# A change to a kernel

A Trainium2 kernel in Tile. Each change is traced through the code before it is run; then its result is given, and at the end why.

## The inputs

From the reference program:

~~~python
D_MODEL = 1024
BATCH = 1
SEQ = 512
DEPTH = 2
CHUNK = 64
N_A_LAYERS = DEPTH // 2
N_B_LAYERS = DEPTH - N_A_LAYERS
GMLP_BLOCK = 128
GMLP_WIDTH = D_MODEL
GMLP_GROUPS = 8
GMLP_GROUP_DIM = GMLP_WIDTH // GMLP_GROUPS
N_HEADS = 16
HEAD_DIM = D_MODEL // N_HEADS
LEFT_CHUNKS = 8
BAND = (LEFT_CHUNKS + 1) * CHUNK
PAD = LEFT_CHUNKS * CHUNK
REL_CLIP = 128
REL_SIZE = 2 * REL_CLIP + 1
D_FF = ((8 * D_MODEL // 3 + 127) // 128) * 128
CONV_WIDTH = 3
EPS = 1e-6
NEG_INF = -1e30
DEPTH_2 = 1
HEAD_DIM_2 = 64
FOX_HEADS = D_MODEL // 2 // HEAD_DIM_2
RWKV_HEADS = D_MODEL // 2 // HEAD_DIM_2
FOX_WIDTH = FOX_HEADS * HEAD_DIM_2
RWKV_WIDTH = RWKV_HEADS * HEAD_DIM_2
D_MIX = FOX_WIDTH + RWKV_WIDTH
Q_BLOCK = 128
RMS_EPS = 1e-6
LNX_EPS = 64e-5
DECAY_LORA = max(32, int(round(1.8 * D_MODEL ** 0.5 / 32)) * 32)
ICLR_LORA = max(32, int(round(1.8 * D_MODEL ** 0.5 / 32)) * 32)
GATE_LORA = max(32, int(round(0.6 * D_MODEL ** 0.8 / 32)) * 32)
FOX_COLS = sum(FOX_SPLITS)
def setup_inputs(seed=0):
    out = dict(first_inputs(seed))
    for name, value in second_inputs(seed + 1).items():
        if name != "x":
            out[name + "_2"] = value
    return out
def setup_inputs(seed=0):
    import zlib
    import numpy as np
    out = dict(_drawn_inputs(seed))
    spreads = {}
    factors = {'kv_norm_g': 3.061,
     'b_norm_g': 5.455,
     'norm1_g_2': 3.347,
     'fox_qn_g_2': 7.299,
     'fox_kn_g_2': 8.0,
     'fox_on_g_2': 18.885,
     'rw_decay_up_2': 8.0,
     'rw_a0_2': 3.077,
     'rw_iclr_up_2': 3.083,
     'rw_lnx_g_2': 21.804,
     'rw_lnx_b_2': 24.329,
     'final_g_2': 7.917,
     'norm2_g_2': 3.243}
    for name, (base, spread) in spreads.items():
        noise = np.random.default_rng([zlib.crc32(name.encode()), seed]).standard_normal(out[name].shape)
        drawn = base * np.exp(spread * noise) if base else spread * noise
        out[name] = __import__('jax').numpy.asarray(drawn.astype(out[name].dtype))
    for name, factor in factors.items():
        out[name] = (out[name] * factor).astype(out[name].dtype)
    return out
~~~

## The kernel

This version passes the check below. Parts that the changes do not touch are left out, as marked.

~~~python
# ... lines 1 to 4 stand in the diff
F32 = mybir.dt.float32
F32R = mybir.dt.float32r
BF16 = mybir.dt.bfloat16
I32 = mybir.dt.int32
AF = mybir.ActivationFunctionType
ALU = mybir.AluOpType
AX = mybir.AxisListType
PSUM = bass.MemoryType.PSUM
DRAM = bass.MemoryType.DRAM
S = 512
D = 1024
KD = D // 128
NT = S // 128
DFF = 2816
NEG = -1e30
class Builder:
    def __init__(self, tc, a, out):
        self.tc, self.nc, self.a, self.out = tc, tc.nc, a, out
        self.dbg = {}
        self.wsz = 2048
        self.rawb = 2
    def mark(self, name):
        pass
    def pool(self, **kw):
        if kw.get("space") is not DRAM:
            kw["reuse_waits"] = "tile"
        return self.tc.tile_pool(**kw)
    def t(self, name="t"):
        return self.tmp.tile([128, S], F32, name=name, tag="t")
    def op(self, dt=F32R, name="op"):
        return self.ops.tile([128, S], dt, name=name, tag="op")
    def split(self, src, name="sp", pool=None):
        nc = self.nc
        pool = pool or self.ops
        hi, lo = (pool.tile([128, S], F32R, name=name + x, tag="op") for x in "hl")
        nc.scalar.copy(hi, src)
        nc.vector.tensor_sub(lo, src, hi)
        return hi, lo
    def split_scaled(self, src, col, name="sg"):
        nc = self.nc
        hi, lo = self.op(name=name + "h"), self.op(name=name + "l")
        nc.scalar.activation(hi, src, AF.Copy, scale=col)
        nc.vector.scalar_tensor_tensor(lo, src, col, hi, op0=ALU.mult, op1=ALU.subtract)
        return hi, lo
    def weights(self, w, k0, nk, c0, cn, gain=None):
        nc = self.nc
        raw = self.wp.tile([128, self.wsz], F32, name="wraw", tag="wraw", bufs=self.rawb)
        hi = self.wp.tile([128, self.wsz], F32R, name="whi", tag="whi")
        lo = self.wp.tile([128, self.wsz], F32R, name="wlo", tag="wlo")
        n = nk * cn
        r3, h3, l3 = (x[:, :n].rearrange("p (k n) -> p k n", k=nk) for x in (raw, hi, lo))
        nc.sync.dma_start(r3, w[k0 * 128:(k0 + nk) * 128, c0:c0 + cn].rearrange("(k p) n -> p k n", p=128))
        if gain is None:
            nc.scalar.copy(hi[:, :n], raw[:, :n])
            nc.vector.tensor_sub(lo[:, :n], raw[:, :n], hi[:, :n])
        else:
            for k in range(nk):
                g = self.col(gain, k0 + k)
                nc.scalar.activation(h3[:, k], r3[:, k], AF.Copy, scale=g)
                nc.vector.scalar_tensor_tensor(l3[:, k], r3[:, k], g, h3[:, k], op0=ALU.mult, op1=ALU.subtract)
        return [(h3[:, k], l3[:, k]) for k in range(nk)]
    def ksplit(self, n, cn):
        out, k = [], 0
        while k < n:
            c = min(self.wsz // cn, n - k)
            out.append((k, c))
            k += c
        return out
    def dense(self, w, krow0, xs, c0, cn, evac, gw=512, gain=None):
        nc = self.nc
        nk = len(xs)
        g0 = 0
        while g0 < cn:
            gn = min(gw, cn - g0)
            nm = -(-gn // 128)
            ps = [self.ps.tile([128, S], F32, name="mm", tag="mm") for _ in range(nm)]
            for (k0, kn) in self.ksplit(nk, gn):
                wt = self.weights(w, krow0 + k0, kn, c0 + g0, gn, gain)
                for m in range(nm):
                    mc = min(128, gn - m * 128)
                    for k in range(kn):
                        wh, wl = wt[k]
                        xh, xl = xs[k0 + k]
                        cols = slice(m * 128, m * 128 + mc)
                        first, last = (k0 + k == 0), (k0 + k == nk - 1)
# ... lines 90 to 92 left out
                    if k0 + kn == nk:
                        evac(g0 // 128 + m, ps[m])
            g0 += gn
    def dense_tok(self, w, xs, c0, evac, gain=None):
        nc = self.nc
        nk = len(xs)
        ps = [self.ps.tile([128, 512], F32, name="mm", tag="mm") for _ in range(NT)]
        for (k0, kn) in self.ksplit(nk, 512):
            wt = self.weights(w, k0, kn, c0, 512, gain)
            for t in range(NT):
                tt = slice(t * 128, t * 128 + 128)
                for k in range(kn):
                    wh, wl = wt[k]
                    xh, xl = xs[k0 + k]
                    first, last = (k0 + k == 0), (k0 + k == nk - 1)
# ... lines 108 to 110 left out
                if k0 + kn == nk:
                    evac(t, ps[t])
# ... lines 113 to 128 left out
        ps = self.ps.tile([128, S], F32, name="rs", tag="rs", bufs=1)
        nc.tensor.matmul(ps, self.ones, acc, start=True, stop=True)
# ... lines 131 to 142 left out
    def residual(self, m, ps):
        nc = self.nc
        nc.vector.tensor_add(self.hT[m], ps, self.hT[m])
        self.sumsq(self.hT[m], self.acc, m == 0)
    def residual2(self, m, ps):
        self.residual(m, ps)
        self.sumsq2(m)
    def sumsq2(self, m):
# ... lines 151 to 154 left out
        nc.scalar.activation(sq, self.hT[m], AF.Square, scale=self.col("final_norm_g", m))
# ... lines 156 to 162 left out
    def setup(self, keep):
# ... lines 164 to 168 left out
        nc.gpsimd.affine_select(ident, ident, pattern=[[1, 128]], base=0, channel_multiplier=-1,
                                compare_op=ALU.is_equal, fill=0.0)
# ... lines 171 to 175 left out
        ps = self.ps.tile([128, S], F32, name="rp", tag="mm")
# ... lines 177 to 179 left out
    def params(self):
# ... lines 181 to 185 left out
        for n in ("a_norm_g", "a_v_norm_g", "kv_norm_g", "b_norm_g", "f_norm_g", "final_norm_g",
# ... lines 187 to 193 left out
        ps = self.ps.tile([128, S], F32, name="rp", tag="mm")
# ... lines 195 to 212 left out
        ps = self.ps.tile([128, S], F32, name="rp", tag="mm")
# ... lines 214 to 233 left out
    def col(self, n, k):
        r, _ = self.cols[n]
        return self.colt[:, r + k:r + k + 1]
    def x_dma(self, h):
        x = self.a["x"].rearrange("b s d -> (b s) d")
        v = [self.op(F32, "xin") for _ in range(NT)]
# ... lines 240 to 242 left out
    def load_x(self):
# ... lines 244 to 247 left out
        for m in range(KD):
# ... lines 249 to 253 left out
            self.xs0.append(self.split_scaled(ps, self.gain0[:, m:m + 1]))
            nc.scalar.copy(self.hT[m], ps)
    def gmlp(self):
# ... lines 257 to 264 left out
        v = [[None, None] for _ in range(NT)]
        vss = self.keep_rstd.tile([128, 2 * NT], F32, name="vss", tag="vss")
        for h in range(2):
            def ev(t, ps, h=h):
                v[t][h] = self.op(F32, "v")
                nc.scalar.activation(v[t][h], ps, AF.Gelu_apprx_tanh, scale=rcol[:, t:t + 1])
                j = self.t("jk")
                nc.vector.scalar_tensor_tensor(j, v[t][h], 1.0, v[t][h], op0=ALU.mult, op1=ALU.mult,
                                               accum_out=vss[:, 2 * t + h:2 * t + h + 1])
            self.dense_tok(w_in, xs, 1024 + 512 * h, ev)
# ... lines 275 to 295 left out
        def ev_u(m, ps):
# ... lines 297 to 305 left out
            nc.vector.scalar_tensor_tensor(s.rearrange("p (n i) -> p n i", n=NT),
                                           p2.rearrange("p (n i) -> p n i", n=NT), self.col("a_v_norm_g", m),
# ... lines 308 to 310 left out
            ys[m] = self.split(s, "y")
        self.dense(w_in, 0, xs, 0, 1024, ev_u)
        self.new_acc()
        self.dense(w_out, 0, ys, 0, 1024, self.residual)
# ... lines 315 to 325 left out
    def ffn(self, l):
# ... lines 327 to 332 left out
        def conv(r, ps):
# ... lines 334 to 337 left out
            nc.scalar.activation(y, y0, AF.Identity, scale=c(2), bias=c(3))
# ... lines 339 to 341 left out
        for h in range(2):
            acts = [None] * 11
            for m0, mn in ((0, 4), (4, 4), (8, 3)):
# ... lines 345 to 347 left out
                def ev_gate(m, ps):
# ... lines 349 to 351 left out
                    acts[m0 + m] = self.split(g, "ac")
                c0 = (h * 11 + m0) * 128
                self.dense(w_in, 0, xs, c0, mn * 128, ev_up)
                self.dense(w_in, 0, xs, DFF + c0, mn * 128, ev_gate)
# ... lines 356 to 359 left out
            else:
                self.new_acc()
                ev_dn = self.residual2 if l else self.residual
            self.dense(w_dn, h * 11, acts, 0, 1024, ev_dn)
    def rel_bias(self):
# ... lines 365 to 367 left out
        rev = self.t("rev")[:16, :384]
        nc.vector.memset(rev, 0.0)
        nc.vector.tensor_scalar(rev[:, 128:383], rb[:, 1:256][:, ::-1], rb[:, 256:257], None, op0=ALU.subtract)
        scr = self.dram.tile([16, 384], F32, name="relscr")
        nc.scalar.dma_start(scr, rev)
        sk = self.relsk = self.dram.tile([16, 128 * 512 + 512], F32, name="relsk")
        pitch = 128 * 512 + 512
        for m in range(8):
            nc.scalar.dma_start(
                bass.AP(tensor=sk.tensor, offset=sk.offset + 2 * m * pitch, ap=[[513, 128], [pitch, 2], [1, 383]]),
                bass.AP(tensor=scr.tensor, offset=scr.offset + 2 * m * 384, ap=[[0, 128], [384, 2], [1, 383]]))
    def rel_tile(self, m):
        nc, sk = self.nc, self.relsk
        pitch = 128 * 512 + 512
        T = self.misc.tile([128, 2, 256], F32, name="relT", tag="relT", bufs=2)
        nc.sync.dma_start(T, bass.AP(tensor=sk.tensor, offset=sk.offset + 2 * m * pitch + 127,
                                     ap=[[512, 128], [pitch, 2], [1, 256]]))
        nc.gpsimd.memset(T[0:64, :, 192:256], NEG)
        return T
    def attn_v(self):
        self.mark("attn_v")
        nc = self.nc
        self.xa = [self.split(self.hT[k]) for k in range(KD)]
        rstd = self.arstd = self.rstd_from(self.acc)
        rcol = self.rstd_cols(rstd)
        v = self.v = [[None, None] for _ in range(NT)]
        for h in range(2):
            def ev_v(t, ps, h=h):
                v[t][h] = self.op(F32, "v")
                nc.scalar.activation(v[t][h], ps, AF.Copy, scale=rcol[:, t:t + 1])
            self.dense_tok(self.a["w_kv"], self.xa, 1024 + 512 * h, ev_v, gain="kv_norm_g")
    def attn_qko(self):
        self.mark("attn_qk")
        tc, nc, a = self.tc, self.nc, self.a
# ... lines 402 to 426 stand in the diff
            if i == 0:
                T[m] = self.rel_tile(m)
            pS = self.ps2.tile([128, S], F32, name="pS", tag="pS")[:, :n * W].rearrange("p (j w) -> p j w", j=n)
            for x, j in enumerate(js):
                for y in range(2):
                    nc.tensor.matmul(pS[:, x], Q[m][j][y][:, i * 128:(i + 1) * 128], K[m][j][:, :W], start=y == 0, stop=y == 1)
            nc.vector.tensor_add(pS[:, :, W - b:], pS[:, :, W - b:], T[m][:, js[0]:js[0] + n, 256 - b:])
            st = self.misc.tile([128, 3, 2], F32, name="st", tag="st", bufs=8)
            nc.vector.tensor_reduce(st[:, 0, :n], pS, axis=AX.X, op=ALU.max, negate=True)
# ... lines 436 to 446 stand in the diff
                for k in range(i + 1):
                    c = slice(x * W + k * 128, x * W + k * 128 + 128)
                    nc.tensor.transpose(pT[:, c], P[:, x, k * 128:(k + 1) * 128], self.ident)
            t = self.t("PT")
            nc.scalar.copy(t[:, :len(js) * W], pT[:, :len(js) * W])
            for x, j in enumerate(js):
                PT[m, i, j] = t[:, x * W:x * W + W]
        def values(m, i):
            if i == 0:
                pO[m] = self.ps2.tile([128, S], F32, name="pO", tag="pO", bufs=1)
            for k in range(i + 1):
                for j in range(2):
                    c = (m % 4) * 128 + 64 * j
# ... lines 460 to 466 stand in the diff
            nc.tensor.matmul(ps, w[1], x[0], start=False, stop=k == KD - 1)
        def column(wt, m, evac):
# ... lines 469 to 481 stand in the diff
                    yield from column(k, m, ev_k)
                    if m % 2 and g < 3:
                        nk = wk(g + 1)
                    yield from column(q, m, ev_q)
                if g < 3:
                    nq = wq(g + 1)
# ... lines 488 to 527 stand in the diff
        self.sc = self.keep.tile([128, KD], F32, name="silc")
        r, k = self.cols["c_2"]
        nc.scalar.activation(self.sc, self.colt[:, r:r + k], AF.Silu)
    def ada_part(self, i):
        nc = self.nc
        w = self.a["ada_w_2"][0]
        acc = self.ada.tile([128, 512], F32, name="adaacc", tag="acc", bufs=1)
        for k in range(KD):
            t = self.ada.tile([128, 512], F32, name="adaw", tag="w", bufs=3)
            nc.sync.dma_start(t, w[k * 128:(k + 1) * 128, i * 512:(i + 1) * 512])
            if k == 0:
                nc.scalar.activation(acc, t, AF.Copy, scale=self.sc[:, 0:1])
            else:
                nc.scalar.activation(t, t, AF.Copy, scale=self.sc[:, k:k + 1])
                nc.gpsimd.tensor_add(acc, acc, t)
        ps = self.ps.tile([128, S], F32, name="adaT", tag="mm")
        for j in range(4):
            nc.tensor.transpose(ps[:, j * 128:(j + 1) * 128], acc[:, j * 128:(j + 1) * 128], self.ident)
        nc.vector.reduce_sum(self.mod[:, 4 * i:4 * i + 4], ps.rearrange("p (j k) -> p j k", j=4), axis=AX.X)
        r, _ = self.cols["ada_b_2"]
        nc.vector.tensor_add(self.mod[:, 4 * i:4 * i + 4], self.mod[:, 4 * i:4 * i + 4],
                             self.colt[:, r + 4 * i:r + 4 * i + 4])
    def gains(self, n, j):
        g = self.keep.tile([128, KD], F32, name=f"gain{j}")
        r, k = self.cols[n]
        self.nc.vector.scalar_tensor_tensor(g, self.mod[:, 8 * j:8 * j + 8], 1.0, self.colt[:, r:r + k],
                                            op0=ALU.add, op1=ALU.mult)
        return g
    RW0 = 2072
    E05 = 0.6065306597126334
    def final_norm1(self):
        self.mark("final_norm1")
        nc = self.nc
        e = 1e-6
        y, s1, n1, n2, r, s2, n3, n4 = (self.t(n) for n in ("rr", "s1", "n1", "n2", "r", "s2", "n3", "n4"))
# ... lines 563 to 569 left out
        f, _ = self.cols["final_norm_g"]
# ... lines 571 to 573 left out
        for k in range(KD):
            t = self.t("nm")
            nc.vector.scalar_tensor_tensor(t, self.hT[k], G[:, k:k + 1], y, op0=ALU.mult, op1=ALU.mult)
            hi, lo = self.op(name="nmh"), self.op(name="nml")
            nc.scalar.activation(hi, t, AF.Identity, bias=sh[:, k:k + 1])
            nc.vector.scalar_tensor_tensor(lo, t, sh[:, k:k + 1], hi, op0=ALU.add, op1=ALU.subtract)
            out.append((hi, lo))
        nc.vector.tensor_scalar(s2, p1, 1.0 / D, e, op0=ALU.mult, op1=ALU.add)
        self.newton_rsqrt(s2, r, n3, n4)
        for k in range(KD):
            nc.vector.scalar_tensor_tensor(self.hT[k], self.hT[k], self.col("final_norm_g", k), r,
                                           op0=ALU.mult, op1=ALU.mult)
        return out
    def consts2(self, pool):
# ... lines 588 to 597 left out
        nc.gpsimd.affine_select(self.mS, self.mS, pattern=[[1, 128]], base=0, channel_multiplier=-1,
                                compare_op=ALU.is_gt, fill=0.0)
        self.mSI = pool.tile([128, 3, 128], F32, name="mSI")
        nc.gpsimd.memset(self.mSI, 1.0)
        for i in range(2):
            nc.gpsimd.affine_select(self.mSI[:, i], self.mSI[:, i], pattern=[[1, 128]], base=0, channel_multiplier=-1,
                                    compare_op=ALU.is_ge, fill=0.0)
# ... lines 605 to 607 left out
        nc.gpsimd.affine_select(self.cmask, self.cmask, pattern=[[-1, 128]], base=0, channel_multiplier=1,
                                compare_op=ALU.is_ge, fill=NEG)
# ... lines 610 to 620 left out
        ps = self.ps.tile([128, S], F32, name="hs", tag=tag, bufs=2)
        self.nc.tensor.matmul(ps, self.blk, src, start=True, stop=True)
        return ps
    def mixed(self, i, ps, dst, n=128):
        nc = self.nc
        r, _ = self.cols["rw_mu_2"]
        nc.scalar.activation(dst[:n], ps[:n], AF.Copy, scale=self.cols2[:n, i:i + 1])
        nc.vector.scalar_tensor_tensor(dst[:n, 1:], ps[:n, :S - 1], self.colt[:n, r + i:r + i + 1], dst[:n, 1:],
                                       op0=ALU.mult, op1=ALU.add)
    def zdense(self, cols, evac):
        nc = self.nc
        w = self.a["w_in_2"][0].rearrange("(k p) n -> p k n", p=128)
        n = sum(c for _, c in cols)
        raw, hi, lo = (self.zw.tile([128, KD, 128], F32 if i == 0 else F32R, name=x, tag=x, bufs=2)
                       for i, x in enumerate(("zraw", "zhi", "zlo")))
        o = 0
        for c0, c in cols:
            nc.sync.dma_start(raw[:, :, o:o + c], w[:, :, c0:c0 + c])
            o += c
        nc.scalar.copy(hi[:, :, :n], raw[:, :, :n])
        nc.vector.tensor_sub(lo[:, :, :n], raw[:, :, :n], hi[:, :, :n])
        ps = self.ps.tile([128, S], F32, name="mm", tag="mm", bufs=2)
        for k in range(KD):
            xh, xl = self.xs[k]
            nc.tensor.matmul(ps[:n], hi[:, k, :n], xh, start=k == 0, stop=False)
            nc.tensor.matmul(ps[:n], hi[:, k, :n], xl, start=False, stop=False)
            nc.tensor.matmul(ps[:n], lo[:, k, :n], xh, start=False, stop=k == KD - 1)
        evac(ps)
    def rwkv_lora(self, R):
# ... lines 650 to 659 left out
        def ev(ps):
            wa = R.tile([128, S], F32, name="wa", tag="k")
            self.mixed(12, ps, wa)
            nc.scalar.activation(self.twd[0:64], wa[0:64], AF.Tanh)
            nc.scalar.copy(self.tad[64:128], wa[64:128])
# ... lines 665 to 673 left out
        self.zdense(((self.RW0 + 1536, 128),), ev)
        self.zdense(((self.RW0 + 1664, 128),), ev0)
        self.zdense(((self.RW0 + 1792, 32), (2048, 24)), ev1)
    def rwkv_pair(self, m, R):
        self.mark(f"rwkv_pair{m}")
        nc = self.nc
        sl = slice(m * 128, m * 128 + 128)
        col = lambda n: self.col(n, m)
        T = lambda n, b=1: R.tile([128, S], F32, name=n, tag=n, bufs=b)
# ... lines 683 to 685 left out
        ps = self.ps.tile([128, S], F32, name="lw", tag="rk", bufs=2)
        nc.tensor.matmul(ps, self.dup[:, sl], self.twd, start=True, stop=True)
        s = T("s", 2)
        nc.scalar.activation(s, ps, AF.Sigmoid, bias=col("rw_w0_2"))
        ps = self.ps.tile([128, S], F32, name="la", tag="rk", bufs=2)
        nc.tensor.matmul(ps, self.dup[:, sl], self.tad, start=True, stop=True)
        ah = T("ah", 2)
        nc.scalar.activation(ah, ps, AF.Sigmoid, bias=col("rw_a0_2"))
# ... lines 694 to 700 left out
        nc.scalar.activation(F, F, AF.Exp, scale=-self.E05)
# ... lines 702 to 704 left out
        nc.scalar.activation(Em, cs, AF.Exp, scale=self.E05)
        nc.scalar.activation(cs, cs, AF.Exp, scale=-self.E05)
        nc.scalar.activation(s, s, AF.Exp, scale=-self.E05)
# ... lines 708 to 711 left out
        nc.scalar.activation(kk, k, AF.Copy, scale=col("rw_k_k_2"))
# ... lines 713 to 727 left out
        for c in range(NT):
            cc = slice(c * 128, c * 128 + 128)
# ... lines 730 to 735 left out
        nc.scalar.activation(kn, ah, AF.Identity, scale=col("rw_k_a_2"), bias=self.cols2[:, 16 + m:17 + m])
# ... lines 737 to 743 left out
        nc.vector.scalar_tensor_tensor(rk, r, col("rw_r_k_2"), kn, op0=ALU.mult, op1=ALU.mult)
# ... lines 745 to 749 left out
    def solve(self, pool):
# ... lines 751 to 765 left out
        for o, src in ((0, X), (1, L)):
            for b in range(4):
                bb = slice(32 * b, 32 * b + 32)
                (nc.sync if b % 2 else nc.scalar).dma_start(self.xdr[:, bb, o, bb], src[bb])
    def rwkv_step_setup(self, W):
# ... lines 771 to 784 left out
        self.P = z("P", [128, 128], 4)
    def rwkv_unit(self, c, p, W):
# ... lines 787 to 789 left out
        cc = slice(c * 128, c * 128 + 128)
# ... lines 791 to 796 left out
        for j in range(2):
            r = slice(64 * j, 64 * j + 64)
            nc.sync.dma_start(pad[r, j], self.fd[p, c, r, 2:4])
        xx = W.tile([128, 2, 2, 128], F32, name="xx", tag="xx", bufs=2)
        h = slice(2 * p, 2 * p + 2)
# ... lines 802 to 809 left out
        nc.scalar.copy(Z, pz)
# ... lines 811 to 814 left out
        nc.scalar.copy(tm, pt)
# ... lines 816 to 825 left out
        for j in range(2):
# ... lines 827 to 832 left out
            G.append(g)
# ... lines 834 to 837 left out
        nc.scalar.copy(Z2, pz)
# ... lines 839 to 843 left out
        P = self.P[p]
# ... lines 845 to 847 left out
        if c:
            nc.tensor.matmul(pr, AT, P, start=False, stop=True)
        nc.scalar.copy(diag(Rp), pr.rearrange("p (j d) -> p j d", j=2))
# ... lines 851 to 860 left out
        py = bank("py", 1)[:, 0]
        if c:
            nc.tensor.matmul(py, P, RT, start=True, stop=False)
        for j in range(2):
            r = slice(64 * j, 64 * j + 64)
            nc.tensor.matmul(py[r], V[:, r], G[j][:, 1], start=c == 0, stop=False)
            nc.tensor.matmul(py[r], U[:, r], G[j][:, 0], start=False, stop=True)
        nc.scalar.copy(self.YT[p][:, cc], py)
        if c < NT - 1:
            if c == 0:
                nc.vector.scalar_tensor_tensor(P, pp, f, self.blk, op0=ALU.mult, op1=ALU.mult)
            else:
                nc.vector.tensor_add(P, pp, P)
                nc.vector.scalar_tensor_tensor(P, P, f, self.blk, op0=ALU.mult, op1=ALU.mult)
    def rwkv_out(self, m, W):
# ... lines 876 to 878 left out
        T = lambda n: W.tile([128, S], F32, name=n, tag=n, bufs=1)
# ... lines 880 to 888 left out
        nc.vector.scalar_tensor_tensor(d, d, self.col("rw_lnx_g_2", m), sv, op0=ALU.mult, op1=ALU.add)
        pg = self.ps.tile([128, S], F32, name="pgate", tag="rk", bufs=2)
        sl = slice(m * 128, m * 128 + 128)
        nc.tensor.matmul(pg, self.gup[0][:, sl], self.sgd[0], start=True, stop=False)
        nc.tensor.matmul(pg, self.gup[1][:32, sl], self.sgd[1][:32], start=False, stop=True)
        nc.vector.scalar_tensor_tensor(yt, d, self.col("rw_lnx_b_2", m), pg, op0=ALU.add, op1=ALU.mult)
        self.ys[4 + m] = yt
    def fox_gates(self, ps, R):
        nc, a = self.nc, self.a
        fb = self.z2.tile([128, 1], F32, name="fb")
        r = slice(32, 40)
# ... lines 900 to 906 left out
        nc.scalar.activation(e[r], e[r], AF.Exp, scale=-1.0)
        nc.scalar.activation(e[r], e[r], AF.Ln, bias=1.0)
        nc.vector.scalar_tensor_tensor(x[r], x[r], 0.0, e[r], op0=ALU.min, op1=ALU.subtract)
# ... lines 910 to 920 left out
    def fox_pair(self, m):
# ... lines 922 to 924 left out
        T = lambda n, b=1: self.fox.tile([128, S], F32, name=n, tag=n, bufs=b)
# ... lines 926 to 929 left out
        for i in range(2):
# ... lines 931 to 933 left out
            mix.append(t)
        def shift_mix(z, g, ps):
            d = T("d")
            nc.scalar.copy(z, ps)
# ... lines 938 to 941 left out
        def normed(z, dst, gcol):
# ... lines 943 to 947 left out
            for j in range(2):
                r = slice(64 * j, 64 * j + 64)
# ... lines 950 to 952 left out
        normed(zk, ka, self.col("fox_kn_g_2", m))
        self.zdense(((128 * m, 128),), lambda ps: nc.scalar.copy(zq, ps))
# ... lines 955 to 960 left out
        nc.scalar.copy(vn, pv)
# ... lines 962 to 964 left out
        for i in range(NT):
            W = (i + 1) * 128
            pO = self.ps.tile([128, 2, 128], F32, name="pO", tag="pO", bufs=1)
            st = self.z2.tile([128, 3, 2], F32, name="st", tag="st", bufs=8)
            for j in range(2):
# ... lines 970 to 972 left out
                nc.vector.tensor_reduce(st[:, 0, j:j + 1], pS[:, :W], axis=AX.X, op=ALU.max, negate=True)
                P = T("P", 2)
                nc.scalar.activation(P[:, :W], pS[:, :W], AF.Exp, bias=st[:, 0, j:j + 1], accum_out=st[:, 1, j:j + 1])
                pT = self.ps.tile([128, S], F32, name="pT", tag="pT", bufs=1)
                for k in range(i + 1):
                    nc.tensor.transpose(pT[:, k * 128:(k + 1) * 128], P[:, k * 128:(k + 1) * 128], self.ident)
                PT = T("PT", 2)
                nc.scalar.copy(PT[:, :W], pT[:, :W])
                for k in range(i + 1):
                    nc.tensor.matmul(pO[:, j], PT[:, k * 128:(k + 1) * 128], vn[:, k * 128:(k + 1) * 128],
                                     start=k == 0, stop=k == i)
            nc.vector.reciprocal(st[:, 2], st[:, 1])
            nc.vector.tensor_mul(ot[:, i], pO.rearrange("p a (b d) -> p (a b) d", b=2)[:, 0:4:3, :],
                                 st[:, 2, :, None].to_broadcast([128, 2, 64]))
# ... lines 987 to 998 left out
        nc.vector.scalar_tensor_tensor(y, pt, self.col("fox_on_g_2", m), sg, op0=ALU.mult, op1=ALU.mult)
    def mixing(self):
# ... lines 1001 to 1019 left out
        right = lambda n, b=1: rs.enter_context(self.pool(name=n, bufs=b, side=self.RIGHT))
        self.yy = right("yy")
        zs = ExitStack()
        zright = lambda n, b=1: zs.enter_context(self.pool(name=n, bufs=b, side=self.RIGHT))
        self.zw, self.z2, self.fox = zright("zw"), zright("z2"), zright("fox")
        self.ps = zs.enter_context(self.pool(name="zps", bufs=1, space=PSUM))
# ... lines 1026 to 1049 left out
        self.wsz = 1024
        with ExitStack() as ms:
# ... lines 1052 to 1054 left out
            with self.pool(name="xo", bufs=1) as xo, self.pool(name="mp", bufs=1) as self.mp, \
# ... lines 1056 to 1059 left out
                with self.pool(name="owp", bufs=2) as self.wp, self.pool(name="ysp", bufs=16) as ysp, \
# ... lines 1061 to 1064 left out
                    self.ys = [self.split(y, "ys", ysp) for y in self.ys]
# ... lines 1066 to 1068 left out
                    nc.scalar.copy(lg[:64], self.pr[:64])
                rs.close()
                self.xp = pool("xp", side=self.RIGHT)
                self.xt = [[self.xp.tile([128, D], F32R, name=f"xt{t}{c}") for c in "hl"] for t in range(NT)]
                self.mj = pool("mj", side=self.RIGHT)
# ... lines 1074 to 1083 left out
    def mix_out(self):
# ... lines 1085 to 1091 left out
        def ev(m, ps):
            nc.vector.scalar_tensor_tensor(self.hT[m], ps, self.mod[:, 16 + m:17 + m], self.hT[m], op0=ALU.mult, op1=ALU.add)
            if m == 0:
                nc.scalar.activation(self.acc, self.hT[m], AF.Square)
            else:
                sq = self.t("sq")
                nc.scalar.activation(sq, self.hT[m], AF.Square)
                (nc.vector if m == KD - 1 else nc.gpsimd).tensor_add(self.acc, self.acc, sq)
                router(m - 1)
            if m < 4:
                for i in (2 * m, 2 * m + 1):
                    if i < self.NER:
                        self.early[(i // 3, i % 3)] = self.piece(i // 3, i % 3, nc.scalar)
        self.dense(self.a["w_out_2"][0], 0, self.ys, 0, 1024, ev, gw=256)
# ... lines 1106 to 1110 left out
    def moe_consts(self):
        nc = self.nc
        M = self.mo
# ... lines 1114 to 1118 left out
        nc.gpsimd.affine_select(tr, tr, pattern=[[1, 128]], base=0, channel_multiplier=-1,
                                compare_op=ALU.is_gt, fill=0.0)
# ... lines 1121 to 1136 left out
        nc.vector.tensor_scalar(self.keyc[:, 1], self.keyc[:, 0], float(self.NSTAT), 0.0, op0=ALU.subtract, op1=ALU.min)
# ... lines 1138 to 1143 left out
        self.units = []
        for n, w in ((self.ONES, 1), (self.PAIRS, 2), (self.FOURS, 4)):
            r = sum(len(u) for u in self.units)
            self.units += [list(range(r + i, r + i + w)) for i in range(0, n, w)]
        nu = len(self.units)
        self.idx = M.tile([128, 64], I32, name="idx")
        self.wt = M.tile([128, nu], F32, name="wt")
# ... lines 1151 to 1187 left out
    def moe_prep(self, lg):
        self.mark("moe_prep")
        nc, a = self.nc, self.a
        Q = self.mq
# ... lines 1192 to 1197 left out
        rc = Q.tile([128, 5, NT], F32, name="rc")
        nc.vector.tensor_scalar(rc[:, 0], pn, 1.0 / D, 1e-6, op0=ALU.mult, op1=ALU.add)
        self.newton_rsqrt(rc[:, 0], rc[:, 1], rc[:, 2], rc[:, 3])
        z, sc, sel = (Q.tile([128, NT, 64], F32, name=n) for n in ("z", "sc", "sel"))
# ... lines 1202 to 1205 left out
        m8 = Q.tile([128, NT, 8, 8], F32, name="m8")
        gs, g8, gm = (Q.tile([128, NT, 8], F32, name=n) for n in ("gs", "g8", "gm"))
# ... lines 1208 to 1218 left out
        nc.vector.tensor_scalar(gm, gm, 1e30, None, op0=ALU.subtract)
# ... lines 1220 to 1228 left out
        maskb = Q.tile([128, NT, 64], BF16, name="maskb")
# ... lines 1230 to 1235 left out
        posu = Q.tile([128, NT, 64], F32, name="posu")
# ... lines 1237 to 1239 left out
        for t in range(NT):
            hn = Q.tile([128, D], F32, name="hn", tag="hn", bufs=4)
            for h in range(2):
# ... lines 1243 to 1246 left out
                c = slice(h * 512, (h + 1) * 512)
                nc.scalar.activation(hn[:, c], ph, AF.Copy, scale=rc[:, 1, t:t + 1])
                nc.gpsimd.tensor_add(hn[:, c], hn[:, c], self.shb[:, c])
            nc.scalar.copy(self.xt[t][0], hn)
# ... lines 1251 to 1254 left out
        ws = Q.tile([128, 2, NT], F32, name="ws")
# ... lines 1256 to 1260 left out
        nc.scalar.copy(vals[:, :, :n, 1], wts[:, :, :n])
        nc.vector.tensor_sub(vals[:, :, :n, 2], wts[:, :, :n], vals[:, :, :n, 1])
        for b in range(n // 2):
            r = slice(2 * b, 2 * b + 2)
            self.slots(oh[b], vals[:, :, r], 2, 128, self.idx[:, r], self.wt[:, r])
# ... lines 1266 to 1274 left out
        key = Q.tile([64, 66], F32, name="key")
        nc.vector.tensor_copy(key[:, 65:66], pc[:64, 64:65])
        nc.vector.scalar_tensor_tensor(key[:, 0:65], pc[:64], 64.0, self.keyc[:64, 0], op0=ALU.mult, op1=ALU.subtract)
        rank = Q.tile([64, 1], F32, name="rank")
        perm = Q.tile([64, 64], F32, name="perm")
# ... lines 1280 to 1283 left out
        nc.scalar.copy(mT[:64], pm[:64])
        nc.scalar.copy(wT[:64], pw[:64])
# ... lines 1286 to 1295 left out
        nc.scalar.copy(vals[:, :, n:, 1], pw[:, :, n:])
        nc.vector.tensor_sub(vals[:, :, n:, 2], pw[:, :, n:], vals[:, :, n:, 1])
        for t in range(NT):
            xr = Q.tile([128, D], F32, name="xr", tag="hn", bufs=4)
            for h in range(2):
# ... lines 1301 to 1303 left out
                nc.scalar.copy(xr[:, h * 512:(h + 1) * 512], ph)
            nc.sync.dma_start(self.racc[0][t * 128:(t + 1) * 128], xr)
    def overflow_list(self):
        nc = self.nc
        M = self.mx
# ... lines 1309 to 1319 left out
        col = M.tile([128, 3], F32, name="ovcol", bufs=1)
        d = self.my.tile([128, 3, 128], F32, name="ovd", tag="y", bufs=3)
        bc = lambda t: t[:, None, :].to_broadcast([128, 4, 64])
        for i, src in enumerate((bc(self.eid[:, 0]), bc(self.slot[:, 0:64]), self.thr)):
            nc.vector.scalar_tensor_tensor(v, c, self.pcol, src, op0=ALU.is_equal, op1=ALU.mult, accum_out=col[:, i:i + 1])
            nc.vector.tensor_scalar(d[:, i], self.ident, col[:, i:i + 1], None, op0=ALU.mult)
# ... lines 1326 to 1331 left out
    def overflow(self):
        self.mark("overflow")
        tc, nc = self.tc, self.nc
        M = self.mo
        why = "made on the chip from counts: within these bounds by construction"
        load = lambda ap, hi: nc.values_load(ap, min_val=0, max_val=hi, skip_runtime_bounds_check_because=why)
        n = load(self.novf[0:1, 0:1], 127)
        with tc.For_i(0, n, 1) as i:
# ... lines 1340 to 1342 left out
            nc.vector.tensor_scalar(p4, self.pos[:, :, bass.ds(r, 1)], self.ovoff[:, bass.ds(i, 1)], None, op0=ALU.subtract)
# ... lines 1344 to 1346 left out
            wt = M.tile([128, 1], F32, name="ovwt")
            oh = self.onehot(p4, 1, 128)
            self.slots(oh, v4, 1, 128, idx, wt)
            job = dict(wt=wt, caps=[(0, 128, idx)], c0=0, parts=[(0, 128)], whole=False, down=False)
            job["raw"] = [[self.piece(bass.ds(e, 1), i) for i in range(3)]]
# ... lines 1352 to 1365 left out
    def slots(self, oh, vals, n, w, idx, wt):
# ... lines 1367 to 1373 left out
        if u == 1:
            sv = self.xp.tile([128, 2, 2], F32, name="svt", tag="svt", bufs=2)
            nc.vector.tensor_copy(sv[:, :n], pt[:, :n, 1:3])
            nc.vector.tensor_add(wt, sv[:, :n, 0], sv[:, :n, 1])
# ... lines 1378 to 1385 left out
        nc.vector.reduce_sum(wt, sv[:, :, :u], axis=AX.XY)
    def batch_slots(self, b):
        rs = self.units[2 * b] + self.units[2 * b + 1]
        n, r = len(rs), slice(rs[0], rs[-1] + 1)
        u = slice(2 * b, 2 * b + 2)
        oh = self.oh[b] = self.onehot(self.pos[:, :, r], n, 256 // n)
        self.slots(oh, self.vals[:, :, r], n, 256 // n, self.idx[:, r], self.wt[:, u])
    def raw(self):
        return self.er.tile([128, 2048], F32, name="er", tag="er")
    def piece(self, e, i, eng=None):
        nc, a = self.nc, self.a
        eng = eng or nc.sync
        if e is None:
# ... lines 1399 to 1403 left out
        if i < 2:
            r = self.raw().rearrange("p (k n) -> p k n", k=4)
            for w, c in ((wg, 0), (wu, 256)):
                eng.dma_start(r[:, :, c:c + 256], at(w, slice(i * 512, i * 512 + 512)).rearrange("(k p) n -> p k n", p=128))
        else:
            r = self.raw().rearrange("p (k n) -> p k n", k=2)
            eng.dma_start(r, at(wd, slice(0, 256)).rearrange("(k p) n -> p k n", p=128))
        return r
    def wsplit(self, r, pool_lo=False):
        nc = self.nc
        hi = self.eh.tile([128, 512], F32R, name="eh", tag="eh")
        lo = self.eh.tile([128, 512], F32R, name="el", tag="el")
        nc.scalar.copy(hi, r)
        if pool_lo:
            nc.gpsimd.tensor_sub(lo, r, hi)
        else:
            nc.vector.tensor_sub(lo, r, hi)
        return hi, lo
    def split_gu(self, job):
        job["gu"] = [[] for _ in job["raw"]]
        for k in range(KD):
            for gu, raw in zip(job["gu"], job["raw"]):
                gu.append(self.wsplit(raw[k // 4][:, k % 4]))
    def split_down(self, job):
        job["dn"] = [[] for _ in job["raw"]]
        for h in range(2):
            for k in range(2):
                for dn, raw in zip(job["dn"], job["raw"]):
                    dn.append(self.wsplit(raw[2][:, k, h * 512:h * 512 + 512]))
    def rows(self, rhs, h, whole):
# ... lines 1434 to 1436 left out
        if not whole:
            x.append(self.my.tile([128, 4, 256], F32R, name="xl", tag="xl", bufs=3))
        for q in range(2):
            for i in range(len(x)):
# ... lines 1441 to 1448 left out
                if i == 0:
                    nc.scalar.copy(dst, px[:, :, :n])
# ... lines 1451 to 1453 left out
    def gate_up(self, job):
# ... lines 1455 to 1457 left out
        for k in range(KD):
            x = [x[:, k % 4] for x in job["xs"][k // 4]]
            for i, (x, w) in enumerate(((x[0], None),) if whole else ((x[0], 0), (x[0], 1), (x[1], 0))):
                for j, (b, n) in enumerate(job["parts"]):
                    c = job["c0"] + b
                    nc.tensor.matmul(pg[b:b + n], x[:, c:c + n],
                                     job["raw"][j][k // 4][:, k % 4] if whole else job["gu"][j][k][w],
# ... lines 1465 to 1467 left out
        if job["wt"] is None:
            nc.vector.tensor_mul(sg, pg[:, 256:512], sg)
        else:
            nc.vector.scalar_tensor_tensor(sg, pg[:, 256:512], job["wt"], sg, op0=ALU.mult, op1=ALU.mult)
    def hidden(self, job):
# ... lines 1473 to 1476 left out
        if job["down"]:
            h = self.mj.tile([128, 2, 128], F32, name="hh", tag="hh", bufs=2)
            nc.scalar.copy(h, ph)
            job["h"] = [h]
        else:
            hh, hl = job["h"] = [self.mj.tile([128, 2, 128], F32R, name="h" + n, tag="h" + n, bufs=2) for n in "hl"]
            nc.scalar.copy(hh, ph)
            nc.vector.tensor_sub(hl, ph, hh)
    def down(self, job):
# ... lines 1486 to 1489 left out
        for h in range(2):
            c = slice(h * 512, h * 512 + 512)
            py = self.psy.tile([128, 512], F32, name="py", tag="py")
            for k in range(2):
                for i, (x, w) in enumerate(((hs[0], None),) if whole else ((hs[0], 0), (hs[0], 1), (hs[1], 0))):
                    for j, (b, n) in enumerate(job["parts"]):
                        nc.tensor.matmul(py[b:b + n], x[:, k, b:b + n],
                                         job["raw"][j][2][:, k, c] if whole else job["dn"][j][2 * h + k][w],
# ... lines 1498 to 1509 left out
    def moe(self):
# ... lines 1511 to 1515 left out
        nu = len(self.units)
        first = dict(S=0, P=self.ONES // 2, Q=(self.ONES + self.PAIRS // 2) // 2)
        order = []
        for b in self.ORDER.split():
# ... lines 1520 to 1524 left out
        def start(n):
# ... lines 1526 to 1528 left out
            if isinstance(u, str):
# ... lines 1530 to 1532 left out
                jobs[u] = dict(wt=None, caps=[(0, 128, self.tid[:, t:t + 1])], parts=[(0, 128)], c0=128 * (t % 2), raw=self.shw, whole=False, down=True)
# ... lines 1534 to 1537 left out
            rs = self.units[u]
            w = 128 // len(rs)
            es = []
            for r in rs:
                if r < self.NSTAT:
                    es.append(r)
                else:
                    e = nc.values_load(self.eidi[0:1, r:r + 1], engines=[mybir.EngineType.SP], min_val=0,
                                       max_val=self.NE - 1, skip_runtime_bounds_check_because=why)
                    es.append(bass.ds(e, 1))
            raw = [[None] * 3 for _ in rs]
            whole = len(rs) > 1 or u < self.WHOLE
            for i in range(3):
                for j, e in enumerate(es):
                    raw[j][i] = self.early[(rs[j], i)] if (rs[j], i) in self.early else self.piece(e, i)
            jobs[u] = dict(whole=whole, down=whole, wt=self.wt[:, u:u + 1], c0=128 * (u % 2), raw=raw,
                           parts=[(w * j, w) for j in range(len(rs))], caps=[(w * j, caps[r], self.idx[:, r:r + 1]) for j, r in enumerate(rs)])
        def gather(n, h):
# ... lines 1556 to 1563 left out
            xs[n] = xs.get(n, []) + [self.rows(rhs, h, jobs[u]["whole"])]
# ... lines 1565 to 1591 left out
        for t in range(NT):
            if t % 2 == 0:
                r = self.raw()
            self.sum1.append(r[:, t % 2 * D:(t % 2 + 1) * D])
# ... lines 1596 to 1600 left out
    def finish(self):
        self.mark("finish")
        nc = self.nc
        self.fgb = self.raw()[:, :D]
        nc.sync.dma_start(self.fgb, self.a["final_g_2"][None, :].to_broadcast([128, D]))
        out = self.out.rearrange("b s d -> (b s) d")
        for t in range(NT):
            r = self.raw()[:, :D]
            j = self.my.tile([128, D], F32, name="rj", tag="y", bufs=3)
            rows = slice(t * 128, t * 128 + 128)
            (nc.sync if t % 2 == 0 else nc.scalar).dma_start(r, self.racc[0][rows])
            nc.vector.tensor_add(r, r, self.sum1[t])
            st = self.mj.tile([128, 4], F32, name="fst", tag="fst", bufs=4)
            nc.scalar.activation(j, r, AF.Square, accum_out=st[:, 0:1])
            nc.vector.tensor_scalar(st[:, 0:1], st[:, 0:1], 1.0 / D, 1e-6, op0=ALU.mult, op1=ALU.add)
            self.newton_rsqrt(st[:, 0:1], st[:, 1:2], st[:, 2:3], st[:, 3:4])
            nc.vector.scalar_tensor_tensor(r, r, st[:, 1:2], self.fgb, op0=ALU.mult, op1=ALU.mult)
            nc.sync.dma_start(out[rows], r)
    def build(self, only=None):
# ... lines 1620 to 1626 left out
        self.hpg = self.pool(name="hp", bufs=1, side=self.RIGHT)
        self.hp = self.hpg.__enter__()
        self.hT = [self.hp.tile([128, S], F32, name=f"hT{m}") for m in range(KD)]
        self.rstg = self.pool(name="rst", bufs=2, side=self.RIGHT)
        self.keep_rstd = self.rstg.__enter__()
        with self.pool(name="wp", bufs=2) as self.wp, self.pool(name="ops", bufs=38) as self.ops, \
                self.pool(name="tmp", bufs=9) as self.tmp, self.pool(name="ada", bufs=1) as self.ada:
            with self.pool(name="ps", bufs=5, space=PSUM) as self.ps:
                self.setup(keep)
                if only is None or "first" in only:
# ... lines 1637 to 1643 left out
            if only is None or "first" in only:
# ... lines 1645 to 1650 left out
            with self.pool(name="ps", bufs=5, space=PSUM) as self.ps:
                if only is None or "first" in only:
# ... lines 1653 to 1673 left out
def kernel(**inputs):
    import numpy as np
    import concourse.bacc as bacc
    from concourse.bass_utils import run_bass_kernel_spmd
# ... lines 1678 to 1688 left out
~~~

## The check

Each version is built for the chip and then run in the instruction-level simulator with its race detector on. The run must end, and the outputs must be finite and agree with the reference within bounds. A version can fail by a data race, a semaphore race, a deadlock, NaN or inf, wrong values, a read of memory that it has not written, or a refusal by the build. The simulator fills memory that was never written with NaN and refuses most reads of bytes that still belong to an earlier tile. Tile gives a tile its slot at its first write; tiles of one tag take their slots in the order in which the code first writes them, while other ready work may be reordered; a deadlock over slots is found when the kernel is built. The race detector takes semaphore waits and drains, with what follows from them, as order. Queue order serves between TensorE's matmuls and transposes, except in the row-tile case below; on another engine it does not order a compute instruction's write after an earlier compute instruction's read, whatever the distance. It also counts as data races, when nothing orders them, two engines on one PSUM bank and 32-partition quadrant, reads included; two matmuls from different row tiles of one tiling mode into one bank and quadrant; and two Pool instructions in which different Q7 cores both read or both write the same 16 partitions, the cores being counted from each operand's start partition. A wait on an engine's compute instruction covers its earlier compute instructions. Most reads of SBUF or PSUM bytes last written under another tensor's name are refused, padding included.

## Change 1, to the kernel above

~~~diff
--- before.py
+++ after.py
@@ -1,4 +1,5 @@
 from contextlib import ExitStack
+import collections
 import concourse.bass as bass
 import concourse.tile as tile
 from concourse import mybir
@@ -402,25 +403,54 @@
         rstd = self.arstd
         os_ = [None] * KD
         K, Q, T, PT, pO = {}, {}, {}, {}, {}
+        side = collections.deque()
+        def flush(n=1000):
+            while side and n:
+                side.popleft()[1]()
+                n -= 1
+        def need(tag):
+            while any(t == tag for t, _ in side):
+                flush(1)
+        def halves(j):
+            return [slice(64 * x, 64 * x + 64) for x in (j, 1 - j)]
         def ev_k(m, ps):
             k = self.t("k")
             nc.vector.tensor_mul(k, ps, rstd)
             K[m] = [self.misc.tile([128, S], F32R, name=f"ks{j}", tag=f"ks{j}", bufs=2) for j in range(2)]
             for j in range(2):
-                r, o = (slice(64 * x, 64 * x + 64) for x in (j, 1 - j))
+                r, o = halves(j)
                 nc.scalar.copy(K[m][j][r], k[r])
                 nc.vector.tensor_sub(K[m][j][o], k[r], K[m][j][r])
         def ev_q(m, ps):
             q = self.t("q")
             nc.vector.scalar_tensor_tensor(q, ps, 0.125, rstd, op0=ALU.mult, op1=ALU.mult)
             Q[m] = [[self.misc.tile([128, S], F32R, name=f"q{n}{j}", tag=f"q{n}{j}", bufs=2) for n in "hl"] for j in range(2)]
+            def parts(j, x):
+                hi, lo = Q[m][j]
+                r = halves(j)[0]
+                nc.scalar.copy(hi[x], q[r])
+                nc.vector.tensor_sub(lo[x], q[r], hi[r])
             for j in range(2):
-                r, o = (slice(64 * x, 64 * x + 64) for x in (j, 1 - j))
-                hi, lo = Q[m][j]
-                for x in (r, o):
-                    nc.scalar.copy(hi[x], q[r])
-                    nc.vector.tensor_sub(lo[x], q[r], hi[r])
-        def probs(m, i, js):
+                for x in halves(j):
+                    side.append((("qk", m), lambda j=j, x=x: parts(j, x)))
+        def weights(w, k0, nk, c0, cn, gain=None):
+            raw = self.wp.tile([128, self.wsz], F32, name="wraw", tag="wraw", bufs=self.rawb)
+            hi = self.wp.tile([128, self.wsz], F32R, name="whi", tag="whi")
+            lo = self.wp.tile([128, self.wsz], F32R, name="wlo", tag="wlo")
+            r3, h3, l3 = (x[:, :nk * cn].rearrange("p (k n) -> p k n", k=nk) for x in (raw, hi, lo))
+            nc.sync.dma_start(r3, w[k0 * 128:(k0 + nk) * 128, c0:c0 + cn].rearrange("(k p) n -> p k n", p=128))
+            def part(k):
+                if gain is None:
+                    nc.scalar.copy(h3[:, k], r3[:, k])
+                    nc.vector.tensor_sub(l3[:, k], r3[:, k], h3[:, k])
+                else:
+                    g = self.col(gain, k0 + k)
+                    nc.scalar.activation(h3[:, k], r3[:, k], AF.Copy, scale=g)
+                    nc.vector.scalar_tensor_tensor(l3[:, k], r3[:, k], g, h3[:, k], op0=ALU.mult, op1=ALU.subtract)
+            for k in range(nk):
+                side.append(((raw.name, k), lambda k=k: part(k)))
+            return [(h3[:, k], l3[:, k], (raw.name, k)) for k in range(nk)]
+        def scores(m, i, js):
             W = (i + 1) * 128
             b = min(W, 256)
             n = len(js)
@@ -436,11 +466,13 @@
             P = self.t("P")[:, :n * W].rearrange("p (j w) -> p j w", j=n)
             for x in range(n):
                 nc.scalar.activation(P[:, x], pS[:, x], AF.Exp, bias=st[:, 0, x:x + 1], accum_out=st[:, 1, x:x + 1])
+            return P, st
+        def probs(m, i, js, P, st):
+            n = len(js)
             nc.vector.reciprocal(st[:, 2, :n], st[:, 1, :n])
             for x in range(n):
                 nc.vector.tensor_scalar(P[:, x], P[:, x], st[:, 2, x:x + 1], None, op0=ALU.mult)
-            return P
-        def transposed(m, i, js, P):
+        def transposed(m, i, js, P, st):
             W = (i + 1) * 128
             pT = self.ps2.tile([128, S], F32, name="pT", tag="pT")
             for x in range(len(js)):
@@ -460,7 +492,9 @@
                     nc.tensor.matmul(pO[m][64 * j:64 * j + 64, i * 128:(i + 1) * 128], self.v[k][m // 4][:, c:c + 64],
                                      PT[m, i, j][:, k * 128:(k + 1) * 128], start=k == 0, stop=k == i)
             if i == NT - 1:
-                os_[m] = self.split(pO[m], "ao")
+                def ev():
+                    os_[m] = self.split(pO[m], "ao")
+                side.appendleft((("o", m), ev))
         def three(ps, w, x, k):
             nc.tensor.matmul(ps, w[0], x[0], start=k == 0, stop=False)
             nc.tensor.matmul(ps, w[0], x[1], start=False, stop=False)
@@ -469,13 +503,15 @@
             ps = self.ps.tile([128, S], F32, name="mm", tag="mm")
             c = slice(m % 2 * 128, m % 2 * 128 + 128)
             for k in range(KD):
-                three(ps, [w[:, c] for w in wt[k]], self.xa[k], k)
+                need(wt[k][2])
+                three(ps, [w[:, c] for w in wt[k][:2]], self.xa[k], k)
                 yield
-            evac(m, ps)
+            side.appendleft((("qk", m), lambda: evac(m, ps)))
         def projections():
-            wk = lambda g: self.weights(a["w_kv"], 0, KD, 256 * g, 256, "kv_norm_g")
-            wq = lambda g: self.weights(a["b_w_q"][0], 0, KD, 256 * g, 256, "b_norm_g")
+            wk = lambda g: weights(a["w_kv"], 0, KD, 256 * g, 256, "kv_norm_g")
+            wq = lambda g: weights(a["b_w_q"][0], 0, KD, 256 * g, 256, "b_norm_g")
             nk, nq = wk(0), wq(0)
+            flush()
             for g in range(KD // 2):
                 k, q = nk, nq
                 for m in (2 * g, 2 * g + 1):
@@ -488,40 +524,62 @@
             self.mark("attn_o")
             self.new_acc()
             gw = 384
+            w = {}
+            def get(g0, k0):
+                if g0 < 1024:
+                    w[g0, k0] = weights(a["b_w_o"][0], k0, 4, g0, min(gw, 1024 - g0))
+            get(0, 0)
+            get(0, 4)
             for g0 in range(0, 1024, gw):
                 n = min(gw, 1024 - g0) // 128
                 ps = [self.ps.tile([128, S], F32, name="mm", tag="mm") for _ in range(n)]
                 for k0 in range(0, KD, 4):
-                    w = self.weights(a["b_w_o"][0], k0, 4, g0, n * 128)
                     for k in range(4):
                         while os_[k0 + k] is None:
                             yield
+                        need(w[g0, k0][k][2])
                         for m in range(n):
-                            three(ps[m], [x[:, m * 128:m * 128 + 128] for x in w[k]], os_[k0 + k], k0 + k)
+                            three(ps[m], [x[:, m * 128:m * 128 + 128] for x in w[g0, k0][k][:2]], os_[k0 + k], k0 + k)
                             yield
+                    get(g0 + gw, k0)
                 for m in range(n):
-                    self.residual(g0 // 128 + m, ps[m])
+                    side.append((None, lambda g0=g0, m=m, p=ps[m]: self.residual(g0 // 128 + m, p)))
         work = projections()
         def fill(n):
             for _ in range(n):
                 next(work, None)
         units = [(m, i, js) for m in range(KD) for i in range(NT) for js in (((0, 1),) if i < 2 else ((0,), (1,)))]
         P = {}
-        with tc.manual_schedule(engines={mybir.EngineType.PE}):
-            fill(16 + self.AHEAD)
+        E = mybir.EngineType
+        with tc.manual_schedule(engines={E.PE, E.DVE, E.Activation}):
+            fill(16)
+            flush(1)
+            fill(1)
+            flush()
+            fill(self.AHEAD)
             for n in range(len(units) + 2):
+                r = n % 6
                 if n < len(units):
-                    P[n] = probs(*units[n])
-                fill(self.FILL[n % 6])
+                    need(("qk", units[n][0]))
+                    P[n] = scores(*units[n])
+                fill(self.FILL[r])
+                flush(self.SIDE[r])
+                if n < len(units):
+                    probs(*units[n], *P[n])
                 if 0 < n <= len(units):
-                    transposed(*units[n - 1], P.pop(n - 1))
-                fill(self.FILL[6 + n % 6])
+                    transposed(*units[n - 1], *P.pop(n - 1))
+                fill(self.FILL[6 + r])
+                flush(self.SIDE[6 + r])
                 if n > 1 and units[n - 2][2][-1] == 1:
                     values(*units[n - 2][:2])
+            flush()
+            need(("o", KD - 1))
             for _ in work:
-                pass
-    AHEAD = 6
+                flush(1)
+            flush()
+    AHEAD = 5
     FILL = (2, 2, 1, 2, 1, 2, 1, 1, 1, 1, 1, 1)
+    SIDE = (1, 1, 1, 1, 1, 1, 2, 2, 2, 2, 2, 2)
     def ada_begin(self):
         nc = self.nc
         self.mod = self.keep.tile([128, 48], F32, name="mod")
~~~

### Trace

1. Hunks in order.
   - Import of `collections`.
   - `side` deque, `flush`, `need`, `halves`. `ev_q` queues its four `parts` (tags `q{h,l}{j}`, bufs 2; tile `q`, tag `t`, bufs 9). A local `weights` queues one `part` per k (tags `wraw`, `whi`, `wlo`).
   - `probs` splits into `scores` (returns P, st) and `probs`. `transposed` gets an extra argument.
   - `values` queues `split(pO[m])` on the left (pO bufs 1, ops bufs 38).
   - `column` calls `need` and queues `evac` on the left (mm banks).
   - Output projection: weights fetched ahead by `get`, residuals queued.
   - Driver: PE, DVE and Activation all in written order; AHEAD 5, SIDE added.

2. Names and closures. `parts` closes over `m` and `q` of its own `ev_q` call, with `j=j, x=x` bound. `part` closes over one `weights` call. `column`'s lambda uses that generator's `m`, `ps`, `evac`, which do not change after it is queued. The residual lambda binds `g0=g0, m=m, p=ps[m]`. `ev` uses the arguments of `values`. `os_` is mutated, not rebound. `probs(*units[n], *P[n])` supplies m, i, js, P, st, and `transposed` likewise. Consistent.
   `raw.name` needs that attribute on the tile. The printed code never reads it, so this remains a small risk. If the name were "wraw" for all, tags of different calls would coincide and `need` would only flush more.

3. Does scores(m) ever run before Q[m] and K[m] exist? `need` only waits for entries already queued, so count nexts. Each column yields 8 times, and its evac is queued on the following next. q of column m is queued at next 16m+17. Before n=0: 16+1+5 = 22 nexts. FILL sums to 10+6 = 16 per six units, and each m has six units. At n=6m: 22+16m, at least 16m+17. For m=0, `flush(1)` runs ev_k(0), next 17 queues ev_q(0), and `flush()` runs it with its four parts. For m=7, n=42: 134 against 129. Closed by `need(("qk", units[n][0]))`, since parts carry the same tag.

4. Inside `parts`: x=r comes first, writing hi[r] and then lo[r]. x=o writes hi[o] and lo[o] = q[r] - hi[r], with hi[r] already written by the earlier FIFO entry. Both SBUF inputs start in the same quadrant, so the Trainium skill's Vector hang rule (two inputs in different quadrants) is not met. Values are as before.

5. K and Q tiles have two slots. K[m+2] is queued at next 16m+41. The last scores of m is at n=6m+5, with 22+16m+8+5 = 16m+35 nexts done. So the write comes after the last read in written order, and Q[m+2] at 16m+49 later still. No cycle.

6. Weight tiles, whi/wlo bufs 2. The first next makes wk(0) and wq(0), and `flush()` writes all sixteen parts. wk(1) is called at next 25, after column(k, 1) has emitted its last matmul. Its parts overwrite wk(0), whose readers are all earlier on PE. wq(g+1) follows q's last column in the same way. Parts are FIFO, so first writes keep tile order. A matmul reading wt[k] comes after `need(wt[k][2])`. wraw readers are these same parts, all emitted before the next use of that slot can be required. Sync is not in the manual set, so a DMA for rel_tile can be chosen past one awaiting a slot.

7. Could PE wait on mm for an evac placed behind something that waits for PE? A column's evac goes to the left of the deque, so a flush reaches it within a unit, before two further columns of eight nexts. The bank count of `ps` is in lines left out; three are in use at once for the output groups, so at least three exist. At next 129 ev_q(7) is on the left and `need(w[0,0][0][2])` flushes it ahead of the first output matmul. It depends only on finished column q7.

8. pO with one bank. values(m,3) runs at n=6m+7 and places the split on the left. values(m+1,0) is at n=6m+8. There r=2: fill(1), flush(1), fill(1), flush(2). Even if an evac lands ahead, three pops reach the split before the matmul into pO[m+1]. For m=7 the trailing `flush()` runs it, so `os_[7]` is set and the `while` ends.

9. ops, 38 slots: xa 16, v 8, os_ two per m. Split m is near n=6m+8. Split 5 at n=38 makes 24+12 = 36. Projection matmuls end at next 128, near n=40. Split 6, at n=44, comes after xa is free. Fits.

10. Tag `t`, 9 slots, in written order: P(n) and P(n-1), 2; PT peaks at three (i=2 pair plus the next, values read at n-2); k, 1; q, held across several flushes, 1. That is 7. Queue load per m: 8 weight parts, two evacs, 4 q parts, one split = 15 against SIDE's 18, so q does not pile up. Whether `new_acc` uses this tag is in lines left out; even one or two more fit. Residual temporaries begin only at the tail.

11. Tail, where residuals are deferred past the next group's matmuls. Group 0 cannot finish before os_[7]. At its end the queue holds four parts of w(384,4), then residuals 0, 1, 2. Group 1's first matmul is emitted before residual 0 and, with three banks, waits for it. What stands before residual 0 on DVE and Activation? Parts of w(384,4): their hi/lo slots came from w(0,4), read by earlier PE instructions. Residual 0 reads group 0's ps and hT, and writes acc. Nothing there needs the blocked matmul, so no cycle. flush(1) per yield brings the residuals out at about the fifth to seventh pops. Group 1 needs w(384,4) only at k=4, and `need` covers it. Group 2 (n=2, g0=768, 256 columns) is the same: `get(g0 + gw, k0)` after the reads of w[384, k0], and `get(1152, ...)` does nothing. Residuals remain in order 0..7, so acc starts with m=0, and the last `flush()` ends them.

12. scores/probs split: reciprocal of st[:, 1] follows the Exp with accum_out, and the division follows it. Side work between them touches neither P nor st. st has 8 slots. `transposed` for n-1 comes after probs(n-1). Tile supplies the semaphores, including those for same-engine reads and PSUM banks, so the reorder opens no unordered pair.

13. Weighing. No fault found. The riskiest place is group 1's matmul into an mm bank whose residual is emitted later; it is closed by the residual depending only on earlier PE work, with `flush(1)` in the tail. Left over are `raw.name` and hidden bank counts, with a slot deadlock as the likeliest failure. The forecast is a pass.

Verdict before the run: it passes the check (chance of passing: 85 in 100).

### Result

The version passed the check.

## Why change 1 passed

A near version read memory that it had not written, or went out of bounds:

~~~text
RuntimeError: Attempt to read data for sbuf tensor qh0_4411 (id: 580) accessed memory that's uninitialized
~~~

From that version to this one (the hunks that bear on the fault; 4 others are left out):

~~~diff
--- before.py
+++ after.py
@@ -407,6 +407,9 @@
         def flush(n=1000):
             while side and n:
-                side.popleft()()
+                side.popleft()[1]()
                 n -= 1
+        def need(tag):
+            while any(t == tag for t, _ in side):
+                flush(1)
         def halves(j):
             return [slice(64 * x, 64 * x + 64) for x in (j, 1 - j)]
@@ -430,5 +433,5 @@
             for j in range(2):
                 for x in halves(j):
-                    side.append(lambda j=j, x=x: parts(j, x))
+                    side.append((("qk", m), lambda j=j, x=x: parts(j, x)))
         def weights(w, k0, nk, c0, cn, gain=None):
             raw = self.wp.tile([128, self.wsz], F32, name="wraw", tag="wraw", bufs=self.rawb)
@@ -501,7 +504,8 @@
             c = slice(m % 2 * 128, m % 2 * 128 + 128)
             for k in range(KD):
-                three(ps, [w[:, c] for w in wt[k]], self.xa[k], k)
+                need(wt[k][2])
+                three(ps, [w[:, c] for w in wt[k][:2]], self.xa[k], k)
                 yield
-            side.appendleft(lambda: evac(m, ps))
+            side.appendleft((("qk", m), lambda: evac(m, ps)))
         def projections():
             wk = lambda g: weights(a["w_kv"], 0, KD, 256 * g, 256, "kv_norm_g")
@@ -556,4 +561,5 @@
                 r = n % 6
                 if n < len(units):
+                    need(("qk", units[n][0]))
                     P[n] = scores(*units[n])
                 fill(self.FILL[r])
~~~

The risky read is `Q[m][j][y]` in `scores`. `ev_q` now only queues its four `parts` on the right of `side`, behind weight parts.

For m=1, `ev_q(1)` is queued at next 33, in the second fill of n=3, and `wq(1)` queues eight parts in the same step. The following `flush(2)` runs `ev_q(1)` and one weight part. n=4 and n=5 pop three each. Before n=6, one weight part and all four `parts` of Q[1] are still queued.

Here `need(("qk", units[n][0]))` pops them all before `scores`, since evac and parts carry the tag `("qk", m)`. The near version lacked that call. Its fill and flush counts are not printed; if they are those of this version, its matmuls would be written before any write of Q[1], whose second slot was still fresh. That matches `qh0_4411 ... uninitialized`; that m=1 is the unit in the message is likely, not printed.

The rule is from the code and the message: a read written before its deferred write gets no dependency on it. In the kernel before change 1 `ev_q` wrote hi and lo at once. In this version m=0 is safe by the plain `flush()` before `fill(self.AHEAD)`.

On a chip. No chip run of this version is shown, and a pass in the simulator leaves that open.

The trace in hindsight. The forecast was right. Step 3 decided it: it counted nexts (22+16m against 16m+17, 134 against 129 for m=7), saw that this only proves `ev_q` is queued, and closed the writes with `need`. It did not count the backlog of five entries at n=6 that makes the call necessary. The pass settles the doubt over `raw.name` in step 2 and, for the build, the slot counts in steps 7 to 11. Step 7 inferred at least three `mm` banks from the three tiles of an output group, and step 11 used that number, since the bank count is in lines left out, and step 10 left the tag use of `new_acc` open.

To carry over. When writes are moved into a deferred queue that is drained by count, count the entries ahead of each write at its first reader, or find the call that drains by name before that reader.
